# A change to a kernel

A Trainium2 kernel in raw Bass. Each change is traced through the code before it is run; then its result is given, and at the end why.

## The inputs

From the reference program:

~~~python
D_MODEL = 1024
BATCH = 1
SEQ = 128
DEPTH = 4
DEC_BATCH = 1
DEC_SEQ = 128
PAST_LEN = 128
GRID_W = 64
MIXER_KINDS = ('attn', 'mlstm', 'gla')
N_MIXERS = 3
EPS = 1e-6
ATT_HEADS = 16
ATT_KV_HEADS = 4
ATT_GROUP = ATT_HEADS // ATT_KV_HEADS
HEAD_DIM = D_MODEL // ATT_HEADS
WINDOW = 128
Q_BLOCK = 128
ROPE_BASE = 10000.0
MLSTM_HEADS = 8
MLSTM_DK = D_MODEL // MLSTM_HEADS
MLSTM_DV = 2 * D_MODEL // MLSTM_HEADS
MLSTM_CHUNK = 64
CONV_W = 3
GLA_HEADS = 4
GLA_DK = D_MODEL // 2 // GLA_HEADS
GLA_DV = D_MODEL // GLA_HEADS
GLA_GATE_RANK = 16
GLA_TAU = 16.0
GLA_CHUNK = 16
N_EXPERTS = 16
N_GROUPS = 4
EXPERTS_PER_GROUP = N_EXPERTS // N_GROUPS
TOP_K = 2
D_EXPERT = D_MODEL // 2
kernel_name = 'hybrid_dit_attn_mlstm_gla_moe_step'
~~~

The reference program's inputs, by name, type and shape:

~~~text
x_prompt: float32 [1, 128, 1024]
x_sample: float32 [1, 128, 1024]
cache_k_0: float32 [1, 128, 4, 64]
cache_v_0: float32 [1, 128, 4, 64]
state_mlstm_C_1: float32 [1, 2, 8, 256, 128]
state_mlstm_n_1: float32 [1, 2, 8, 128]
state_mlstm_m_1: float32 [1, 2, 8]
state_gla_S_2: float32 [1, 2, 4, 128, 256]
cache_k_3: float32 [1, 128, 4, 64]
cache_v_3: float32 [1, 128, 4, 64]
c: float32 [1, 1024]
c_ctx: float32 [1024]
w_mod: float32 [4, 1024, 6144]
b_mod: float32 [4, 6144]
norm1_g: float32 [4, 1024]
norm2_g: float32 [4, 1024]
final_g: float32 [1024]
router_w: float32 [1024, 16]
router_b: float32 [16]
moe_wg: float32 [4, 16, 1024, 512]
moe_wu: float32 [4, 16, 1024, 512]
moe_wd: float32 [4, 16, 512, 1024]
attn0_w_qkv: float32 [1024, 1536]
attn0_sink: float32 [16]
attn0_w_o: float32 [1024, 1024]
mlstm1_w_in: float32 [1024, 6176]
mlstm1_b_gates: float32 [32]
mlstm1_conv: float32 [3, 2048]
mlstm1_norm_g: float32 [2048]
mlstm1_w_out: float32 [2048, 1024]
gla2_w_in: float32 [1024, 3072]
gla2_w_a1: float32 [2, 1024, 16]
gla2_w_a2: float32 [2, 16, 512]
gla2_b_a: float32 [2, 512]
gla2_norm_g: float32 [1024]
gla2_w_out: float32 [1024, 1024]
attn3_w_qkv: float32 [1024, 1536]
attn3_sink: float32 [16]
attn3_w_o: float32 [1024, 1024]
~~~

## The kernel

This version passes the check below. Parts that the changes do not touch are left out, as marked.

~~~python
from contextlib import ExitStack
import numpy as np
import concourse.bass as bass
from concourse import mybir
F32 = mybir.dt.float32
I32 = mybir.dt.int32
ALU = mybir.AluOpType
ACT = mybir.ActivationFunctionType
AX = mybir.AxisListType
P = 128
D = 1024
T = 128
N2 = 2 * T
KD = D // P
DEPTH = 4
EPS = 1e-6
HEADS, KV, HD = 16, 4, 64
MH, MDK, MDV = 8, 128, 256
GH, GDK, GDV = 4, 128, 256
# ... lines 20 to 25 stand in the diff
NB = T // GB
CONST = {}
def constants():
    cols, at = [], 0
    def add(name, a):
        nonlocal at
        full = np.zeros((P, a.shape[1]), np.float32)
        full[:a.shape[0]] = a
        CONST[name] = (at, at + a.shape[1])
        cols.append(full)
        at += a.shape[1]
    i = np.arange(P)
    add("ident", np.eye(P))
    add("ones", np.ones((P, P)))
# ... lines 40 to 42 left out
    pos = np.where(f[:, None] < half, (i // 64)[None, :], (i % 64)[None, :]).astype(np.float32)
    ang = pos * inv.astype(np.float32)[f % nf][:, None]
# ... lines 45 to 72 left out
    add("code_e", np.broadcast_to(np.tile(np.arange(16.0), 3), (P, 48)))
# ... lines 74 to 78 left out
PR = {"n1": 0, "n2": 32, "fin": 64, "cc": 72, "cl": 80, "mg": 88, "gg": 104, "ba": 112,
      "bm": 128, "conv": 320, "n0": 368}
NPR = 384
def plan_chunks():
    chunks = []
    mod = lambda l, lo, hi: [("mod", l, c) for c in range(lo, hi)]
    chunks += mod(0, 0, 4)
    chunks += [("qkv", 0, 2)] + mod(0, 4, 8) + [("qkv", 0, 0)] + mod(0, 8, 12) + [("qkv", 0, 1)] + mod(1, 0, 8)
    chunks += [("wo", 0, 0), ("wo", 0, 1)]
    for l in range(DEPTH):
        if l == 1:
            for c in range(12):
                chunks += [("min", 1, c)] + (mod(2, c, c + 1) if c < 8 else [])
            chunks += [("c0", 1, 0)] + [("mout", 1, (c, r)) for c in range(2) for r in range(2)]
        if l == 2:
            for c in range(6):
                chunks += [("gin", 2, c)] + (mod(3, 2 * c, 2 * c + 2) if c < 4 else [])
            chunks += [("s0", 2, 0)] + [("gout", 2, c) for c in range(2)]
        if l == 3:
# ... lines 98 to 104 stand in the diff
def mod_count(l, c):
    return 14 * l + c + 1 + (c > 3) + (c > 9)
WARM = (8, 2, 8, 4, 8, 1)
UNITS = [(0, c) for c in range(4, 12)] + [(1, c) for c in range(4)]
# ... lines 109 to 115 left out
STEP = {name: (sem, i + 1) for sem, names in STEPS.items() for i, name in enumerate(names)}
def program(nc, I, O):
    with ExitStack() as ctx:
        def sb(name, shape, dt=F32):
            return ctx.enter_context(nc.sbuf_tensor(name, shape, dt))
        sems = {}
        def S(name):
            name = STEP[name][0] if name in STEP else name
            if name not in sems:
                sems[name] = ctx.enter_context(nc.semaphore(name))
            return sems[name]
        PS = ctx.enter_context(nc.psum_tensor("PS", [P, 8, 512], F32))
        ring = sb("ring", [P, RING, 8, 512])
        CN = sb("consts", [P, NCONST])
        PRM = sb("prm", [P, NPR])
        X = sb("X", [P, KD, N2])
        H = sb("H", [P, KD, N2])
        SQ = sb("SQ", [P, KD, N2])
        RS = sb("RS", [P, 2, N2])
        MC = sb("MC", [P, 2, 96])
        CS = sb("CS", [P, KD, 32])
        RW = sb("RW", [P, KD, NE])
        RB = sb("RB", [P, NE])
        SK = sb("SK", [P, 2, HEADS])
# ... lines 140 to 146 stand in the diff
        def shaped(v, shape):
            if len(shape) == 2:
                return v.rearrange("p (a b) -> p a b", a=shape[0])
            if len(shape) == 3:
# ... lines 151 to 154 left out
        def ar(at, *shape):
            n = int(np.prod(shape))
            assert at + n <= ARN, (at, shape)
            return shaped(arena[:, at:at + n], shape)
        def sq(at, *shape):
            return shaped(SQ[:, :, :].rearrange("p a b -> p (a b)")[:, at:at + int(np.prod(shape))], shape)
        def sm(at, *shape):
            return shaped(small[:, at:at + int(np.prod(shape))], shape)
        def c_(name):
            a, b = CONST[name]
            return CN[:, a:b]
        def prm(name, n, off=0):
            return PRM[:, PR[name] + off:PR[name] + off + n]
        def bank(b, lo=0, hi=512):
            return PS[:, b, lo:hi]
        def mod_col(l, v, k, s):
            j = (v * 8 + k) * 2 + s
            return MC[:, l % 2, j:j + 1]
        def last(ap, n):
            return ap.unsqueeze(len(ap.shape)).broadcast_to(list(ap.shape) + [n])
        def mid(ap, n):
# ... lines 176 to 195 stand in the diff
        KDUP = ar(2560, KV, 3, T)
        KC = ar(4096, 512)
        VL = ar(4608, 256)
        CV = ar(4864, 256)
# ... lines 200 to 213 left out
        mRAW = sq(0, 4, N2)
        mROW = sq(1024, 4, N2)
        mSC, mEM = sm(0, N2), sm(256, N2)
        mAC = sm(512, 2, 40)
        mQS = H[:, :, :].rearrange("p a b -> p (a b)").rearrange("p (d h t) -> p d h t", d=2, h=MH)
# ... lines 219 to 240 left out
        def serial(eng):
            count = {}
            def run(ins, sem):
                sem = STEP[sem][0] if sem in STEP else sem
                ins.then_inc(S(sem), 1)
                count[sem] = count.get(sem, 0) + 1
                eng.wait_ge(S(sem), count[sem])
            return run
        def wait(eng, sem, v):
            if not isinstance(v, int) or v > 0:
                eng.wait_ge(S(sem), v)
        def after(eng, name):
            eng.wait_ge(S(name), STEP[name][1])
        def landed(pe, n, i=0):
            pe.wait_ge(S(f"landed{n % RING}"), 16 * (n // RING + 1) + 16 * i)
            return slot_view(CHUNKS[n][0], n % RING)
        def slot_view(kind, slot):
            v = ring[:, slot].rearrange("p a b -> p (a b)")
            if kind in ("wd", ):
                return v.rearrange("p (k n) -> p k n", k=4)
            if kind == "c0":
                return v.rearrange("p (k n) -> p k n", k=32)
            if kind == "s0":
                return v[:, 0:2048].rearrange("p (k n) -> p k n", k=8)
            return ring[:, slot]
        def used(n):
            kind, l, c = CHUNKS[n]
            a = l // 3
            return {"mod": lambda: ("mod_rows", 12 * l + c + 1),
                    "qkv": lambda: ("a_kv", 2 * a + 2) if c == 2 else ("a_q", 8 * a + 4 * c + 4),
                    "wo": lambda: ("a_y", 8 * a + 4 * c + 4),
                    "min": lambda: [("l_qk", 4 * c + 4), ("l_v", 2 * c - 6), ("l_o", 4 * c - 28)][c // 4],
                    "c0": lambda: ("l_h", MH),
                    "mout": lambda: ("l_y", 4 * c[0] + 4) if c[1] else ("l_y0", c[0] + 1),
# ... lines 275 to 283 stand in the diff
            if kind == "mod":
                return cols(I["w_mod"][l], c)
            if kind == "qkv":
                return cols(I[f"attn{l}_w_qkv"], c)
            if kind == "wo":
                return cols(I[f"attn{l}_w_o"], c)
            if kind == "min":
                return cols(I["mlstm1_w_in"], c)
            if kind == "mout":
                return cols(I["mlstm1_w_out"], c[0], c[1])
            if kind == "gin":
                return cols(I["gla2_w_in"], c)
            if kind == "gout":
                return cols(I["gla2_w_out"], c)
            if kind == "c0":
                return I["state_mlstm_C_1"][0].rearrange("d h (j p) k -> p (d h j) k", p=P)
            if kind == "s0":
                return I["state_gla_S_2"][0].rearrange("d h k v -> k (d h) v")
            return expert_weights(kind, l, c)
        def expert_weights(kind, l, e):
            return I["moe_" + kind][l, bass.ds(e, 1)].rearrange("o (p k) n -> p (o k) n", p=P)
# ... lines 305 to 310 left out
        def _(sp):
            def load(n):
                kind, l, c = CHUNKS[n]
                if n == 1:
                    sp.wait_ge(S("load_p"), 16 * 12)
                    sp.wait_ge(S("load_x"), 32)
                if n >= RING:
                    wait(sp, *used(n - RING))
                sp.dma_start(slot_view(kind, n % RING), src_of(kind, l, c)).then_inc(S(f"landed{n % RING}"), 16)
            n = 0
            for l in range(DEPTH):
                while n < POS["wg", l, 0]:
# ... lines 323 to 326 left out
                sp.wait_ge(S("x"), KD * (2 * l + 2))
                sp.wait_ge(S("out"), (32, 80, 112, 144)[l])
                def weight(j, p, par, i):
                    kind = CHUNKS[n + j][0]
                    sem, count = used(n + j)
                    step = 2
                    slot = (n + j) % RING
                    if j < 2:
                        sp.wait_ge(S(f"landed{slot}"), 16 * ((n + j) // RING + par) + 32 * i)
                        dst = EXTRA[j] if par else slot_view(kind, slot)
# ... lines 337 to 343 stand in the diff
                    for par in range(2):
                        for j in range(6):
                            weight(j, 2 * i + par, par, i)
                n += 3 * NE
                sp.wait_ge(S("table"), l + 1)
                nx = sp.value_load(EXI[0:1, 16:17], min_val=0, max_val=8)
                before = sp.value_load(EXI[0:1, 17:18], min_val=1, max_val=64)
                with sp.If(nx > 0):
                    for j in range(3):
                        wait(sp, *used(n - 6 + 2 * j))
                    with sp.Fori(0, nx) as i:
                        e = sp.value_load(EXI[0:1, bass.ds(i, 1)], min_val=0, max_val=NE - 1)
                        sp.wait_ge(S("x_down"), before + i)
                        for j, w in enumerate(("wg", "wu", "wd")):
                            sp.dma_start(slot_view(w, (n - 6 + 2 * j) % RING), expert_weights(w, l, e)).then_inc(S(f"x_landed{j}"), 16)
                sp.wait_ge(S("x_down"), before + nx)
            sp.wait_ge(S("y_sb"), 4)
            sp.dma_start(O["y_prompt"][0], XR[:, 0]).then_inc(S("out"), 16)
            sp.dma_start(O["y_sample"][0], XR[:, 1]).then_inc(S("out"), 16)
            sp.wait_ge(S("out"), 16 * (4 + 3 + 2 + 2))
            for j in range(2):
                sp.wait_ge(S(f"out_C{j}"), 16 * MH)
        @block.gpsimd
        def _(pool):
# ... lines 368 to 371 left out
            for d in range(2):
                for g in range(2):
                    at = 16 * d + 8 * g
                    pool.dma_start(WGT[:, :, g, 32 * d:32 * d + 8], gates[:, :, at:at + 8]).then_inc(S("load_g"), 16)
                    pool.dma_start(BGT[32 * d:32 * d + 8, g:g + 1],
# ... lines 377 to 382 stand in the diff
            for d in range(2):
                for h in range(MH):
                    r = 8 * d + h
                    pool.tensor_copy(mN0[:, r, 32 * d + h:32 * d + h + 1], prm("n0", 1, r)).then_inc(S("n0"), 1)
            pool.wait_ge(S("x"), KD * 4)
            pool.memset(WA1, 0.0).then_inc(S("pad"), 1)
# ... lines 389 to 398 stand in the diff
            A = nc.scalar.activation
            def load(dst, src, sem):
                act.dma_start(dst, src).then_inc(S(sem), 16)
            load(CN[:, :], I["consts"], "load_c")
# ... lines 403 to 417 left out
            for a, l in enumerate((0, 3)):
# ... lines 419 to 557 left out
            def gla():
                after(act, "g_u")
                run(A(gU, PS[0:64, 4, 0:N2], ACT.Copy), "g_u_sb")
                def qk(m):
                    act.wait_ge(S("g_qk"), m + 1)
                    dst = (gQ if m < 4 else gK)[:, 2 * (m % 4):2 * (m % 4) + 2]
# ... lines 564 to 580 left out
                for i in range(2 * NB):
                    d, blk, lo, hi = gla_block(i)
# ... lines 583 to 592 left out
                for h in range(GH):
                    act.wait_ge(S("g_o"), h + 1)
                    v = bank(h).rearrange("p (j n) -> p j n", j=2)
                    run(A(gOG[:, 2 * h:2 * h + 2], v, ACT.Copy), "g_os")
# ... lines 597 to 600 left out
                run(A(mROW[0:8, 1], PS[0:8, 6, 0:N2], ACT.Sqrt, bias=c_("eps")[0:8], scale=1.0 / GDV), "g_root")
                for i in range(4):
                    act.wait_ge(S("g_s"), i + 1)
                    run(A(gSO[:, 2 * i:2 * i + 2], bank(i).rearrange("p (a b) -> p a b", a=2), ACT.Copy), "g_s_sb")
                for d in range(2):
                    load(O["S"][0, d].rearrange("h k v -> k h v"), gSO[:, 4 * d:4 * d + 4], "out")
            def moe(l):
                act.wait_ge(S("logitT"), l + 1)
                run(A(RT[0:NE, 0:N2], PS[0:NE, 5, 0:N2], ACT.Copy), "logitT_sb")
                run(A(RT[0:1, 480:481], eps1, ACT.Sigmoid), "scalar")
                act.wait_ge(S("logit"), l + 1)
                run(A(RT[:, 256:288], bank(4, 0, 32), ACT.Sigmoid), "score")
                for b in range(4):
                    if l + 1 < DEPTH and b < 3:
                        mod(l + 1, 9 + b)
# ... lines 616 to 645 stand in the diff
                with act.If(nx > 0):
                    with act.Fori(0, nx) as i:
                        act.wait_ge(S("x_up"), before + i)
                        evac(SG[0:64], PS[0:64, 4], ACT.Silu, "x_silu", before + i)
                        act.wait_ge(S("x_down"), before + i + 1)
                        evac(YS[0:64, 0:512], PS[0:64, 4], ACT.Copy, "x_part", before + i)
                        evac(YS[0:64, 512:1024], PS[0:64, 5], ACT.Copy, "x_ys", before + i)
            for c in range(4):
                mod(0, c)
            for l in range(DEPTH):
# ... lines 656 to 663 left out
                moe(l)
            norm(2 * DEPTH)
            for k in range(KD):
                act.wait_ge(S("xn"), KD * 2 * DEPTH + k + 1)
                run(A(H[:, k], H[:, k], ACT.Copy, scale=prm("fin", 1, k)), "h0")
# ... lines 669 to 673 left out
        def _(pe):
            mm, tp = pe.matmul, pe.transpose
            def group(out, pairs, sem=None, first=True, final=True, fill=None):
# ... lines 677 to 681 left out
                if sem:
                    ins.then_inc(S(sem), 1)
# ... lines 684 to 689 left out
            pe.nop().then_inc(S("x_down"), 1)
            pe.nop().then_inc(S("x_scatter"), 1)
# ... lines 692 to 702 left out
            def mod_rows(l, c):
                w = landed(pe, POS["mod", l, c])
                if l or c:
                    before = (l, c - 1) if c else (l - 1, 11)
                    pe.wait_ge(S("mod"), mod_count(*before))
# ... lines 708 to 711 left out
            def mod_cols(l, c):
                pe.wait_ge(S("mod_sb"), 12 * l + c + 1)
                rows = MPW if l and c >= 8 else MP[l]
# ... lines 715 to 717 left out
            def sumsq(n):
                pe.wait_ge(S("mod"), mod_count(0, 3) if n == 0 else mod_count((n + 1) // 2, 7) if n % 2 and n < 7 else mod_count(min(n // 2, 3), 11))
                for k in range(KD):
                    pe.wait_ge(S("sq"), KD * n + k + 1)
# ... lines 722 to 815 left out
            def out_proj(sem, base, n0, src, r):
                for c in range(2):
                    w = landed(pe, n0 + c)
                    for m in range(4 * c, 4 * c + 4):
                        if m >= 4:
                            pe.wait_ge(S("x"), KD * (r + 1) + m - 3)
                        group(bank(m % 4, 0, N2), zip(tile(w, m % 4), [src[:, k] for k in range(KD)]), sem)
            def mlstm():
# ... lines 824 to 877 left out
                pe.wait_ge(S("n0"), 16)
# ... lines 879 to 899 left out
                for h in range(MH):
                    wait(pe, "l_c_sb", h - 1)
                    for j in range(2):
                        at = MDV * h + P * j
# ... lines 904 to 911 left out
                tp(PS[0:16, 4, 128:256], mNS, ident).then_inc(S("l_nT"), 1)
# ... lines 913 to 919 left out
                for h in range(MH):
                    wait(pe, "l_hq", h - 3)
                    for j in range(2):
                        at = MDV * h + P * j
# ... lines 924 to 953 left out
            def gla():
# ... lines 955 to 984 left out
                for i in range(2 * NB):
# ... lines 986 to 989 left out
                    d, blk, lo, hi = gla_block(i)
# ... lines 991 to 1011 left out
                for h in range(GH):
                    for j in range(2):
                        at = GDV * h + P * j
# ... lines 1015 to 1044 left out
            def moe(l):
                n0 = POS["wg", l, 0]
# ... lines 1047 to 1049 left out
                for k in range(KD):
                    h_ready(n, k)
                    ins = mm(PS[0:NE, 5, 0:N2], RW[:, k], H[:, k], start=(k == 0), stop=(k == KD - 1))
                ins.then_inc(S("logitT"), 1)
                for s in range(2):
                    for c in range(2):
                        for k in range(4 * c, 4 * c + 4):
                            ins = tp(bank(2 * s + c, P * (k % 4), P * (k % 4) + P), H[:, k, T * s:T * s + T], ident)
                        ins.then_inc(S("ht"), 1)
                pe.wait_ge(S("logitT_sb"), l + 1)
                for s in range(2):
                    ins = tp(bank(4, NE * s, NE * s + NE), RT[0:NE, T * s:T * s + T], ident[0:NE, 0:NE])
# ... lines 1062 to 1065 left out
                        mod_cols(l + 1, c)
                warm(WARM[3] if l + 1 < DEPTH else WARM[4])
                pe.wait_ge(S("routed"), l + 1)
                M = RT[:, 384:416].rearrange("p (s e) -> p s e", s=2)
# ... lines 1070 to 1096 stand in the diff
                        ins = tp(bank(b, P * f, P * f + P), HID[:, P * f:P * f + P], ident)
                    ins.then_inc(S(sem), 1)
                def down(ws, j, b):
                    for f in range(4):
# ... lines 1101 to 1172 stand in the diff
                mod_rows(0, c)
                mod_cols(0, c)
            for l in range(DEPTH):
                sumsq(2 * l)
# ... lines 1177 to 1187 left out
                moe(l)
            sumsq(2 * DEPTH)
            for c in range(2):
                pe.wait_ge(S("h0"), KD * 2 * DEPTH + 4 * c + 4)
                for s in range(2):
                    for k in range(4 * c, 4 * c + 4):
                        ins = tp(bank(2 * s + c, P * (k % 4), P * (k % 4) + P), H[:, k, T * s:T * s + T], ident)
                    ins.then_inc(S("yT"), 1)
        @block.vector
        def _(v):
# ... lines 1198 to 1204 stand in the diff
                v.wait_ge(S("xT"), b + 1)
                for k in (2 * b, 2 * b + 1):
                    run(v.tensor_copy(X[:, k], bank(b, N2 * (k % 2), N2 * (k % 2) + N2)), "x")
            v.wait_ge(S("load_b"), 48)
            def mod(l, c):
# ... lines 1210 to 1212 left out
                if c in (3, 9):
                    vec, g = (1, "n1") if c == 3 else (4, "n2")
                    mv = m[:, 8 * vec:8 * vec + 8]
                    run(stt(mv, mv, 1.0, last(prm(g, 8, 8 * l), 2), ALU.add, ALU.mult), "mod")
            def norm(n, l=None, vec=None):
# ... lines 1218 to 1220 left out
                def xn(k):
                    tt(H[:, k], X[:, k], RS[:, 1], ALU.mult).then_inc(S("xn"), 1)
                xn(0)
                for k in range(KD):
                    if k + 1 < KD:
                        xn(k + 1)
                    if l is not None:
                        v.wait_ge(S("xn"), KD * n + k + 1)
                        ts(H[:, k, T:N2], H[:, k, T:N2], mod_col(l, vec + 1, k, 1), mod_col(l, vec, k, 1), ALU.mult, ALU.add).then_inc(S("h1"), 1)
            def residual(sem, base, l, vec, src):
                for m in range(KD):
                    if sem:
                        v.wait_ge(S(sem), base + m + 1)
                    y = src(m)
                    stt(X[:, m, 0:T], y[:, 0:T], mod_col(l, vec, m, 0), X[:, m, 0:T], ALU.mult, ALU.add)
                    stt(X[:, m, T:N2], y[:, T:N2], mod_col(l, vec, m, 1), X[:, m, T:N2], ALU.mult, ALU.add).then_inc(S("x"), 1)
# ... lines 1237 to 1278 left out
            def mlstm():
# ... lines 1280 to 1290 left out
                def both(dst, src, init, op1, ones_=ones):
                    for d in range(2):
                        for s in range(2):
                            rows = slice(32 * d, 32 * d + 8)
# ... lines 1295 to 1363 left out
            def gla():
# ... lines 1365 to 1385 left out
                def diff(i):
                    d, blk, lo, hi = gla_block(i)
# ... lines 1388 to 1396 left out
                for i in range(2 * NB):
                    if i + 1 < 2 * NB:
                        diff(i + 1)
                    d, blk, lo, hi = gla_block(i)
# ... lines 1401 to 1439 left out
            def moe(l):
                def two(at, n=NE):
                    return RT[:, at:at + 2 * n].rearrange("p (s e) -> p s e", s=2)
                def flat(at, n):
                    return RT[:, at:at + n]
                def go(ins, sem="dve"):
                    run(ins, sem)
                sc, sel, M, cmb, rk = two(256), two(288), two(384), two(416), two(448)
# ... lines 1448 to 1451 left out
                lo = RT[:, 528:544].rearrange("p (g a) -> p g a", a=2)
# ... lines 1453 to 1462 left out
                def best(src, prio, n, out, s0):
                    mx, eq = flat(s0, 2), flat(s0 + 8, 2 * n).rearrange("p (s e) -> p s e", s=2)
# ... lines 1465 to 1467 left out
                    go(v.tensor_reduce(mx, eq, AX.X, ALU.max))
                    go(tt(out, eq, last(mx, n), ALU.is_equal))
                gm = flat(572, 8).rearrange("p (s g) -> p s g", s=2)
                best(t1.rearrange("p (s g) -> p s g", s=2), c_("gprio"), NG, gm, 600)
                big = flat(584, 8)
                go(ts(big, flat(572, 8), 1.0, 1e30, ALU.subtract, ALU.mult))
                sg = RT[:, 288:320].rearrange("p (g e) -> p g e", e=EPG)
                go(tt(sg, sg, last(flat(572, 8), EPG), ALU.mult))
                go(tt(sg, sg, last(big, EPG), ALU.add))
                oh1, oh2 = two(640), two(672)
                best(sel, c_("prio"), NE, oh1, 720)
                if l + 1 < DEPTH:
                    mod(l + 1, 10)
                go(stt(sel, oh1, -2e30, sel, ALU.mult, ALU.add))
                best(sel, c_("prio"), NE, oh2, 720)
                go(tt(M, oh1, oh2, ALU.add), "routed")
                if l + 1 < DEPTH:
                    mod(l + 1, 11)
                go(tt(cmb, M, sc, ALU.mult))
                ws = flat(800, 2)
                go(v.tensor_reduce(ws, cmb, AX.X, ALU.add))
                go(v.reciprocal(ws, ws))
# ... lines 1490 to 1508 stand in the diff
                def by_k(hid):
# ... lines 1510 to 1546 stand in the diff
                    go(v.memset(cum, 0.0), "dve")
                go(ts(fx[:, 17:18], cum, 1.0, None, ALU.add), "dve")
# ... lines 1549 to 1564 stand in the diff
                with v.If(nx > 0):
# ... lines 1566 to 1586 stand in the diff
                v.wait_ge(S("x_scatter"), before + nx)
                residual(None, 0, l, 5, lambda m: bank(m // 2, N2 * (m % 2), N2 * (m % 2) + N2))
            for c in range(4):
                mod(0, c)
            for l in range(DEPTH):
# ... lines 1592 to 1596 left out
                moe(l)
# ... lines 1598 to 1617 left out
~~~

## The check

Each version is built for the chip and then run in the instruction-level simulator with its race detector on. The run must end, and the outputs must be finite and agree with the reference within bounds. A version can fail by a data race, a semaphore race, a deadlock, NaN or inf, wrong values, a read of memory that it has not written, or a refusal by the build. The simulator fills memory that was never written with NaN and refuses most reads of bytes that still belong to an earlier tile.

## Change 1, to the kernel above

~~~diff
--- before.py
+++ after.py
@@ -20,6 +20,7 @@
 NE, NG, EPG = 16, 4, 4
 FE = 512
 SLOTS = 64
+DENSE = 4 * T
 NPAIR = NE // 2
 RING = 6
 GB = 32
@@ -98,7 +99,7 @@
             chunks += [("qkv", 3, c) for c in (2, 0, 1)] + [("wo", 3, c) for c in range(2)]
         if l + 1 < DEPTH:
             chunks += mod(l + 1, 8, 12)
-        chunks += [(w, l, p + NPAIR * e) for p in range(NPAIR) for w in ("wg", "wu", "wd") for e in range(2)]
+        chunks += [(w, l, 2 * p + e) for p in range(NPAIR) for w in ("wg", "wu", "wd") for e in range(2)]
     return chunks
 CHUNKS = plan_chunks()
 POS = {chunk: n for n, chunk in enumerate(CHUNKS)}
@@ -140,7 +141,7 @@
         WGT = sb("WGT", [P, KD, 2, 40])
         BGT = sb("BGT", [40, 2])
         M0 = sb("M0", [40, 2])
-        EXI = sb("EXI", [1, 24], I32)
+        EXI = sb("EXI", [1, 48], I32)
         small = sb("small", [P, 640])
         ARN = 17800
         arena = sb("arena", [P, ARN])
@@ -176,20 +177,24 @@
             return ap.unsqueeze(1).broadcast_to([ap.shape[0], n, ap.shape[1]])
         ident, ones = c_("ident"), c_("ones")
         BANKS = ((4, 5), (6, 7))
+        GBANK = (0, 1, 2, 3, 6, 7, 4, 5)
         XR = ar(0, 2, 1024)
         PT = ar(4096, 3, P)
-        HT = ar(0, 2, 1024)
-        XG = ar(3072, KD, P)
-        SG = ar(4096, FE)
-        HID = ar(4608, FE)
-        HTS = ar(5120, FE // P, P)
-        WTS = ar(2048, 2, 320)
-        YS = ar(6144, 1024)
-        PB = ar(7168, 2, 2, SLOTS)
-        WB = ar(7424, 2, 2, SLOTS)
-        RT = ar(7680, 1920)
+        XD = ar(0, KD, DENSE + SLOTS)
+        SG = ar(4608, FE)
+        HID = ar(5120, FE)
+        HTS = ar(5632, FE // P, P)
+        WTS = ar(6144, 2, N2)
+        WB = ar(6656, 2, 2, SLOTS)
+        RT = ar(6912, 1920)
+        HT = sq(0, 2, 1024)
+        XG = sq(0, 2, KD, P)
+        hflat = H[:, :, :].rearrange("p a b -> p (a b)")
+        YS = hflat[:, 0:1024]
+        PD = hflat[:, 0:1024].rearrange("p (s q) -> p s q", s=2)
+        PLACE = hflat[:, 1024:1536]
         EXTRA = [ar(9608 + 4096 * e, 8, 512) for e in range(2)]
-        MPW = ar(6144, 512)
+        MPW = ar(8832, 512)
         MP = [ar(16000, 512), ar(16000, 512), ar(12288, 512), ar(15360, 512)]
         QT = ar(0, 8, N2)
         KR = ar(2048, 2, N2)
@@ -275,9 +280,9 @@
                     "gin": lambda: ("g_qk", 4 * c + 4) if c < 2 else ("g_v", 2 * c - 2) if c < 4 else ("g_r", 4 * c - 12),
                     "s0": lambda: ("g_o", GH),
                     "gout": lambda: ("g_y", 4 * c + 4),
-                    "wg": lambda: ("up", 2 * (NPAIR * l + c % NPAIR) + 1),
-                    "wu": lambda: ("up", 2 * (NPAIR * l + c % NPAIR) + 2),
-                    "wd": lambda: ("down", 2 * (NPAIR * l + c % NPAIR) + 2)}[kind]()
+                    "wg": lambda: ("up", 2 * (NPAIR * l + c // 2) + 1),
+                    "wu": lambda: ("up", 2 * (NPAIR * l + c // 2) + 2),
+                    "wd": lambda: ("down", 2 * (NPAIR * l + c // 2) + 2)}[kind]()
         def src_of(kind, l, c):
             def cols(w, j, r=0):
                 return w.rearrange("(k p) n -> p k n", p=P)[:, 8 * r:8 * r + 8, 512 * j:512 * j + 512]
@@ -337,7 +342,7 @@
                     else:
                         sp.wait_ge(S(sem), count - step + step * par + 2 * step * i)
                         dst = slot_view(kind, slot)
-                    sp.dma_start(dst, expert_weights(kind, l, p + NPAIR * (j % 2))).then_inc(S(f"landed{slot}"), 16)
+                    sp.dma_start(dst, expert_weights(kind, l, 2 * p + j % 2)).then_inc(S(f"landed{slot}"), 16)
                 for j in range(6):
                     weight(j, 1, 1, 0)
                 with sp.Fori(1, NPAIR // 2) as i:
@@ -377,6 +382,23 @@
                                    I["mlstm1_b_gates"][at:at + 8].rearrange("(h o) -> h o", o=1)).then_inc(S("load_g"), 16)
                 pool.dma_start(M0[32 * d:32 * d + 8, 1:2], I["state_mlstm_m_1"][0, d].rearrange("(h o) -> h o", o=1)).then_inc(S("load_g"), 16)
             pool.dma_start(RW[:], I["router_w"].rearrange("(k p) n -> p k n", p=P)).then_inc(S("load_g"), 16)
+            def moe(l):
+                n0 = NPAIR * l
+                pool.wait_ge(S("ht"), 4 * (l + 1))
+                pool.tensor_copy(PLACE[:, 0:N2], c_("slot1")).then_inc(S("place"), 1)
+                pool.tensor_scalar(PLACE[:, N2:DENSE], c_("slot1"), float(N2), None, ALU.add).then_inc(S("place"), 1)
+                pool.memset(XD[:, :, DENSE:DENSE + SLOTS], 0.0).then_inc(S("place"), 1)
+                pool.wait_ge(S("place"), 3 * (l + 1))
+                pool.wait_ge(S("offs"), l + 1)
+                pool.wait_ge(S("xd_act"), 4 * (l + 1))
+                pool.wait_ge(S("xd_dve"), 4 * (l + 1))
+                for p in range(NPAIR):
+                    if p >= 2:
+                        pool.wait_ge(S("up"), 2 * (n0 + p) - 2)
+                    for e in range(2):
+                        at = pool.value_load(EXI[0:1, 18 + 2 * p + e:19 + 2 * p + e], min_val=0, max_val=DENSE)
+                        pool.tensor_copy(XG[:, p % 2, :, SLOTS * e:SLOTS * e + SLOTS], XD[:, :, bass.ds(at, SLOTS)]).then_inc(S("xg"), 1)
+            moe(0)
             pool.wait_ge(S("x"), KD * 3)
             pool.memset(mN0, 0.0).then_inc(S("pad"), 1)
             pool.wait_ge(S("pad"), 5)
@@ -389,10 +411,13 @@
             pool.wait_ge(S("pad"), 6)
             for d in range(2):
                 pool.dma_start(WA1[:, :, 32 * d:32 * d + 16], I["gla2_w_a1"][d].rearrange("(k p) n -> p k n", p=P)).then_inc(S("load_a"), 16)
+            moe(1)
             pool.wait_ge(S("x"), KD * 5)
             pool.wait_ge(S("out"), 80)
             for d in range(2):
                 pool.dma_start(WA2[32 * d:32 * d + 16, :], I["gla2_w_a2"][d]).then_inc(S("load_a2"), 16)
+            moe(2)
+            moe(3)
         @block.scalar
         def _(act):
             run = serial(act)
@@ -616,30 +641,29 @@
                     act.wait_ge(S("ht"), 4 * l + b + 1)
                     rows = HT[:, b // 2].rearrange("t (k p) -> t p k", k=KD)[:, 64 * (b % 2):64 * (b % 2) + 64]
                     run(A(rows, bank(b).rearrange("t (p k) -> t p k", k=KD), ACT.Copy), "ht_sb")
+                for j in range(0, KD, 2):
+                    act.wait_ge(S("gather"), KD * l + j + 1)
+                    run(A(XD[:, j, 0:DENSE], bank(GBANK[j]), ACT.Copy), "xd_act")
                 def evac(dst, src, func, sem, value):
                     A(dst, src, func).then_inc(S(sem), 1)
                     act.wait_ge(S(sem), value)
-                def wts(n, par, b):
-                    act.wait_ge(S("turn_w"), n + 1)
-                    evac(WTS[:, par, 0:N2 + 1], bank(b, 0, N2 + 1), ACT.Copy, "wts", n + 1)
-                def pair(n, par, more=True):
+                def pair(n, par):
                     here = BANKS[par]
                     act.wait_ge(S("up"), 2 * n + 1)
                     evac(SG, bank(here[0]), ACT.Silu, "silu", n + 1)
-                    if more:
-                        wts(n + 1, 1 - par, here[1])
+                    act.wait_ge(S("turn_w"), n + 1)
+                    evac(WTS[:, par], bank(here[1], 0, N2), ACT.Copy, "wts", n + 1)
                     for j in range(2):
                         act.wait_ge(S("down"), 2 * n + j + 1)
                         evac(YS[:, 512 * j:512 * j + 512], bank(here[j]), ACT.Copy, "ys", 2 * n + j + 1)
                 n0 = NPAIR * l
-                wts(n0, 0, BANKS[0][0])
                 pair(n0, 0)
                 pair(n0 + 1, 1)
                 with act.Fori(1, NPAIR // 2 - 1) as i:
                     pair(2 * i + n0, 0)
                     pair(2 * i + (n0 + 1), 1)
                 pair(n0 + 6, 0)
-                pair(n0 + 7, 1, False)
+                pair(n0 + 7, 1)
                 act.wait_ge(S("table"), l + 1)
                 nx = act.value_load(EXI[0:1, 16:17], min_val=0, max_val=8)
                 before = act.value_load(EXI[0:1, 17:18], min_val=1, max_val=64)
@@ -1070,27 +1094,24 @@
                 mm(bank(5, 0, NE), c_("lt"), M[:, 0], start=True, stop=True)
                 mm(bank(5, NE, 2 * NE), c_("lt"), M[:, 1], start=True, stop=False)
                 mm(bank(5, NE, 2 * NE), ones, M[:, 0], start=False, stop=True)
-                mm(PS[0:1, 5, 32:48], ones[:, 0:1], M[:, 0], start=True, stop=False)
-                mm(PS[0:1, 5, 32:48], ones[:, 0:1], M[:, 1], start=False, stop=True).then_inc(S("rank"), 1)
+                mm(bank(5, 32, 48), ones, M[:, 0], start=True, stop=False)
+                mm(bank(5, 32, 48), ones, M[:, 1], start=False, stop=True).then_inc(S("rank"), 1)
                 pe.wait_ge(S("ht_sb"), 4 * (l + 1))
-                def pick(out, rows, onehot, first, final):
-                    return mm(out, rows, onehot, start=first, stop=final, skip_group_check=True)
-                def gather(banks, sem, rows=P):
-                    for k in range(KD):
-                        for s in range(2):
-                            ins = pick(bank(banks[k // 4], P * (k % 4), P * (k % 4) + rows), HT[:, s, P * k:P * k + P],
-                                       PB[:, s].rearrange("p e t -> p (e t)")[:, 0:rows], s == 0, s == 1)
+                def gather():
+                    for s in range(2):
+                        pe.wait_ge(S("pd"), 2 * l + s + 1)
+                        for k in range(KD):
+                            ins = mm(bank(GBANK[k]), HT[:, s, P * k:P * k + P], PD[:, s], start=(s == 0), stop=(s == 1), skip_group_check=True)
+                            if s:
+                                ins.then_inc(S("gather"), 1)
+                def turn_w(b, sem):
+                    for s in range(2):
+                        ins = tp(bank(b, T * s, T * s + T), WB[:, s].rearrange("p e t -> p (e t)"), ident)
                     ins.then_inc(S(sem), 1)
-                def turn_w(b, sem, rows=P):
-                    for s in range(2):
-                        tp(PS[0:rows, b, T * s:T * s + T], PB[:, s].rearrange("p e t -> p (e t)")[:, 0:rows], ident)
-                    for s in range(2):
-                        ins = mm(PS[0:rows, b, N2:N2 + 1], WB[:, s].rearrange("p e t -> p (e t)")[:, 0:rows], ones[:, 0:1], start=(s == 0), stop=(s == 1))
-                    ins.then_inc(S(sem), 1)
-                def up(ws, b, sem):
+                def up(xg, ws, b, sem):
                     for k in range(KD):
                         for e, w in enumerate(ws):
-                            ins = mm(PS[64 * e:64 * e + 64, b, :], XG[:, k, 64 * e:64 * e + 64], w[:, k], start=(k == 0), stop=(k == KD - 1))
+                            ins = mm(PS[64 * e:64 * e + 64, b, :], xg[:, k, 64 * e:64 * e + 64], w[:, k], start=(k == 0), stop=(k == KD - 1))
                     ins.then_inc(S(sem), 1)
                 def turn_h(b, sem):
                     for f in range(4):
@@ -1101,72 +1122,68 @@
                         for e, w in enumerate(ws):
                             ins = mm(PS[64 * e:64 * e + 64, b, :], HTS[:, f, 64 * e:64 * e + 64], w[:, f, 512 * j:512 * j + 512], start=(f == 0), stop=(f == 3))
                     return ins
-                def scatter(par, sem, first=False, rows=P):
-                    for t in range(8):
-                        ins = pick(bank(t // 2, N2 * (t % 2), N2 * (t % 2) + N2), YS[0:rows, P * t:P * t + P], WTS[0:rows, par, 0:N2],
-                                   first and t % 2 == 0, True)
-                    ins.then_inc(S(sem), 1)
-                def pair(n, par, i, first=False, more=True):
-                    here, there = BANKS[par], BANKS[1 - par]
+                def scatter(par, tiles, first=False, rows=P):
+                    for t in tiles:
+                        ins = mm(bank(t // 2, N2 * (t % 2), N2 * (t % 2) + N2), YS[0:rows, P * t:P * t + P], WTS[0:rows, par],
+                                 start=first and t % 2 == 0, stop=True, skip_group_check=True)
+                    return ins
+                def pair(n, par, i):
+                    here = BANKS[par]
+                    first = isinstance(i, int) and i == 0
+                    opens = isinstance(i, int) and i == 1
                     pe.wait_ge(S("xg"), 2 * n + 2)
                     for g in range(2):
                         ws = [landed(pe, n0 + 2 * g + e, i) for e in range(2)]
-                        up(EXTRA if g == 0 and par else ws, here[g], "up")
+                        up(XG[:, par], EXTRA if g == 0 and par else ws, here[g], "up")
                     if not first:
                         pe.wait_ge(S("ys"), 2 * n)
-                        scatter(1 - par, "scatter", first=(isinstance(i, int) and i == 1))
+                        scatter(1 - par, range(4), opens)
                     pe.wait_ge(S("hid"), n + 1)
                     turn_h(here[0], "turn_h")
-                    if more:
-                        pe.wait_ge(S("pw"), 8 * n + 16)
-                        turn_w(here[1], "turn_w")
-                        gather(there, "gather")
+                    pe.wait_ge(S("pw"), 4 * n + 4)
+                    turn_w(here[1], "turn_w")
+                    if not first:
+                        scatter(1 - par, range(4, 8), opens).then_inc(S("scatter"), 1)
                     pe.wait_ge(S("hts"), n + 1)
                     ws = [landed(pe, n0 + 4 + e, i) for e in range(2)]
                     down(ws, 0, here[0]).then_inc(S("down"), 1)
-                    if more:
-                        pe.wait_ge(S("wts"), n + 2)
+                    pe.wait_ge(S("wts"), n + 1)
                     down(ws, 1, here[1]).then_inc(S("down"), 1)
                 q0 = NPAIR * l
                 if l + 1 < DEPTH:
                     pe.wait_ge(S("mod"), mod_count(l + 1, 11))
                 warm(WARM[5])
-                pe.wait_ge(S("pw"), 8 * q0 + 4)
-                gather(BANKS[1], "gather")
-                pe.wait_ge(S("pw"), 8 * (q0 + 1))
-                turn_w(BANKS[0][0], "turn_w")
-                pe.wait_ge(S("wts"), q0 + 1)
-                pair(q0, 0, 0, first=True)
+                gather()
+                pair(q0, 0, 0)
                 pair(q0 + 1, 1, 1)
                 with pe.Fori(1, NPAIR // 2 - 1) as i:
                     pair(2 * i + q0, 0, 2 * i)
                     pair(2 * i + (q0 + 1), 1, 2 * i + 1)
                 pair(q0 + 6, 0, 6)
-                pair(q0 + 7, 1, 7, more=False)
+                pair(q0 + 7, 1, 7)
                 pe.wait_ge(S("ys"), 2 * (q0 + 8))
-                scatter(1, "scatter")
+                scatter(1, range(8)).then_inc(S("scatter"), 1)
                 pe.wait_ge(S("table"), l + 1)
                 nx = pe.value_load(EXI[0:1, 16:17], min_val=0, max_val=8)
                 before = pe.value_load(EXI[0:1, 17:18], min_val=1, max_val=64)
                 with pe.If(nx > 0):
                     with pe.Fori(0, nx) as i:
-                        pe.wait_ge(S("x_pw"), before + i)
-                        gather((6, 7), "x_gather", 64)
-                        turn_w(5, "x_turn_w", 64)
+                        pe.wait_ge(S("x_pw"), 2 * before + 2 * i + 1)
+                        turn_w(5, "x_turn_w")
                         pe.wait_ge(S("x_xg"), before + i)
                         pe.wait_ge(S("x_wts"), before + i)
                         for j in range(2):
                             pe.wait_ge(S(f"x_landed{j}"), 16 * before + 16 * i)
-                            up([slot_view("wg", (n0 + 42 + 2 * j) % RING)], 4 + j, ("x_up", "x_up2")[j])
+                            up(XG[:, 0], [slot_view("wg", (n0 + 42 + 2 * j) % RING)], 4 + j, ("x_up", "x_up2")[j])
                         pe.wait_ge(S("x_hid"), before + i)
                         turn_h(6, "x_turn_h")
                         pe.wait_ge(S("x_hts"), before + i)
                         pe.wait_ge(S("x_landed2"), 16 * before + 16 * i)
-                        down([slot_view("wd", (n0 + 46) % RING)], 0, 4)
-                        down([slot_view("wd", (n0 + 46) % RING)], 1, 5).then_inc(S("x_down"), 1)
-                        pe.wait_ge(S("scatter"), q0 + 8)
+                        ws = [slot_view("wd", (n0 + 46) % RING)]
+                        down(ws, 0, 4)
+                        down(ws, 1, 5).then_inc(S("x_down"), 1)
                         pe.wait_ge(S("x_ys"), before + i)
-                        scatter(0, "x_scatter", rows=64)
+                        scatter(0, range(8), rows=64).then_inc(S("x_scatter"), 1)
             for c in range(4):
                 if c == 0:
                     pe.wait_ge(S("x"), 8)
@@ -1198,7 +1215,7 @@
             run = serial(v)
             tt, ts, stt = v.tensor_tensor, v.tensor_scalar, v.scalar_tensor_tensor
             run(v.memset(PT, 0.0), "zero_rows")
-            v.nop().then_inc(S("x_p"), 3)
+            v.nop().then_inc(S("x_pw"), 1)
             after(v, "prmT")
             run(v.tensor_copy(PRM[:, :], bank(4, 0, NPR)), "prm")
             for b in range(4):
@@ -1490,19 +1507,31 @@
                 go(tt(cmb, cmb, last(ws, NE), ALU.mult))
                 v.wait_ge(S("rank"), l + 1)
                 go(stt(rk, bank(5, 0, 2 * NE).rearrange("p (s e) -> p s e", s=2), 1.0, M, ALU.add, ALU.mult))
-                cnt = RT[0:1, 804:820]
-                go(v.tensor_copy(cnt, PS[0:1, 5, 32:48]))
+                cnt, cum_e, off = RT[:, 804:820], RT[:, 976:992], RT[:, 992:1008]
+                go(v.tensor_copy(cnt, bank(5, 32, 48)))
+                go(v.tensor_tensor_scan(cum_e, ones[:, 0:16], cnt, 0.0, ALU.mult, ALU.add))
+                go(tt(off, cum_e, cnt, ALU.subtract))
+                pos, at = two(1840), two(1880)
+                go(tt(at, M, mid(off, 2), ALU.mult))
+                go(tt(pos, rk, at, ALU.add))
+                far, near = RT[:, 1872:1874], RT[:, 1874:1876]
+                go(v.tensor_reduce(far, pos, AX.X, ALU.max))
+                go(v.tensor_reduce(near, pos, AX.X, ALU.add))
+                go(tt(near, near, far, ALU.subtract))
+                v.wait_ge(S("place"), 3 * (l + 1))
+                for s in range(2):
+                    go(ts(PD[:, s], PLACE, far[:, s:s + 1], None, ALU.is_equal))
+                    go(stt(PD[:, s], PLACE, near[:, s:s + 1], PD[:, s], ALU.is_equal, ALU.add), "pd")
+                go(v.tensor_copy(EXI[0:1, 18:34], off[0:1]), "offs")
                 S1 = c_("slot1")
-                def slots(e, s, y, lo, weighted):
+                def slots(e, s, y, lo):
                     r, c = [t[:, s, e:e + 1] if isinstance(e, int) else t[:, s, bass.ds(e, 1)] for t in (rk, cmb)]
-                    if weighted:
-                        return ts(WB[:, s, y], lo, r, c, ALU.is_equal, ALU.mult)
-                    return ts(PB[:, s, y], lo, r, None, ALU.is_equal)
+                    return ts(WB[:, s, y], lo, r, c, ALU.is_equal, ALU.mult)
                 def weights(p, n):
                     wait(v, "turn_w", n)
-                    for j in range(8):
-                        slots(p + NPAIR * (j // 2 % 2), j % 2, j // 2 % 2, S1[:, 0:SLOTS], j >= 4).then_inc(S("pw"), 1)
-                    v.wait_ge(S("pw"), 8 * n + 8)
+                    for j in range(4):
+                        slots(2 * p + j // 2, j % 2, j // 2, S1[:, 0:SLOTS]).then_inc(S("pw"), 1)
+                    v.wait_ge(S("pw"), 4 * n + 4)
                 def copy(dst, src, sem, value):
                     v.tensor_copy(dst, src).then_inc(S(sem), 1)
                     v.wait_ge(S(sem), value)
@@ -1510,37 +1539,34 @@
                     return hid.rearrange("s (k q) -> s q k", k=FE // P)
                 def row(x):
                     return x.rearrange("s (q k) -> s q k", k=FE // P)
-                def xg(n, banks):
-                    v.wait_ge(S("gather"), n + 1)
-                    for j in range(2):
-                        copy(XG[:, 4 * j:4 * j + 4], bank(banks[j]).rearrange("p (k t) -> p k t", k=4), "xg", 2 * n + j + 1)
-                def pair(n, par, more=True):
-                    here, there = BANKS[par], BANKS[1 - par]
+                def pair(n, par):
+                    here = BANKS[par]
                     v.wait_ge(S("up"), 2 * n + 2)
                     v.wait_ge(S("silu"), n + 1)
-                    v.wait_ge(S("wts"), n + 1)
-                    stt(by_k(HID), row(SG), WTS[:, par, N2:N2 + 1], row(bank(here[1])), ALU.mult, ALU.mult).then_inc(S("hid"), 1)
+                    tt(by_k(HID), row(SG), row(bank(here[1])), ALU.mult).then_inc(S("hid"), 1)
                     v.wait_ge(S("hid"), n + 1)
                     v.wait_ge(S("turn_h"), n + 1)
                     copy(HTS, bank(here[0]).rearrange("p (f t) -> p f t", f=4), "hts", n + 1)
-                    if more:
-                        xg(n + 1, there)
                 n0 = NPAIR * l
+                for j in range(1, KD, 2):
+                    v.wait_ge(S("gather"), KD * l + j + 1)
+                    go(v.tensor_copy(XD[:, j, 0:DENSE], bank(GBANK[j])), "xd_dve")
                 weights(0, n0)
-                xg(n0, BANKS[1])
-                weights(1, n0 + 1)
                 fl, cu = RT[0:1, 832:880], RT[0:1, 880:928]
                 for b in range(3):
-                    go(ts(RT[0:1, 832 + 16 * b:848 + 16 * b], cnt, 64.0 * (b + 1), None, ALU.is_gt), "dve")
+                    go(ts(RT[0:1, 832 + 16 * b:848 + 16 * b], cnt[0:1], 64.0 * (b + 1), None, ALU.is_gt), "dve")
                 go(v.tensor_tensor_scan(cu, ones[0:1, 0:48], fl, 0.0, ALU.mult, ALU.add), "dve")
                 go(tt(fl, fl, cu, ALU.mult), "dve")
                 eq = RT[0:1, 1024:1408].rearrange("p (j i) -> p j i", j=8)
                 ec = RT[0:1, 1408:1792].rearrange("p (j i) -> p j i", j=8)
                 go(tt(eq, mid(fl, 8), last(c_("j1")[0:1], 48), ALU.is_equal), "dve")
-                fx = RT[0:1, 1792:1816]
-                for j, code in enumerate(("code_e", "code_b")):
-                    go(tt(ec, eq, mid(c_(code)[0:1], 8), ALU.mult), "dve")
-                    go(v.tensor_reduce(fx[:, 8 * j:8 * j + 8], ec, AX.X, ALU.add), "dve")
+                fx = RT[0:1, 1792:1834]
+                first = RT[0:1, 928:976]
+                go(tt(first.rearrange("p (b e) -> p b e", b=3), c_("code_b")[0:1].rearrange("p (b e) -> p b e", b=3), mid(off[0:1], 3), ALU.add), "dve")
+                for at, code in ((0, c_("code_e")[0:1]), (8, c_("code_b")[0:1]), (34, first)):
+                    go(tt(ec, eq, mid(code, 8), ALU.mult), "dve")
+                    go(v.tensor_reduce(fx[:, at:at + 8], ec, AX.X, ALU.add), "dve")
+                go(v.tensor_copy(EXI[0:1, 34:42], fx[:, 34:42]), "dve")
                 go(v.tensor_copy(fx[:, 16:17], cu[:, 47:48]), "dve")
                 cum = sm(632, 8)[0:1, 0:1]
                 if l == 0:
@@ -1549,16 +1575,17 @@
                 go(tt(cum, cum, cu[:, 47:48], ALU.add), "dve")
                 go(v.tensor_copy(EXI[0:1, 0:18], fx[:, 0:18]), "table")
                 pair(n0, 0)
+                weights(1, n0 + 1)
+                pair(n0 + 1, 1)
                 weights(2, n0 + 2)
-                pair(n0 + 1, 1)
-                weights(3, n0 + 3)
                 with v.Fori(1, NPAIR // 2 - 1) as i:
                     pair(2 * i + n0, 0)
+                    weights(2 * i + 1, 2 * i + (n0 + 1))
+                    pair(2 * i + (n0 + 1), 1)
                     weights(2 * i + 2, 2 * i + (n0 + 2))
-                    pair(2 * i + (n0 + 1), 1)
-                    weights(2 * i + 3, 2 * i + (n0 + 3))
                 pair(n0 + 6, 0)
-                pair(n0 + 7, 1, False)
+                weights(7, n0 + 7)
+                pair(n0 + 7, 1)
                 nx = v.value_load(EXI[0:1, 16:17], min_val=0, max_val=8)
                 before = v.value_load(EXI[0:1, 17:18], min_val=1, max_val=64)
                 v.wait_ge(S("scatter"), n0 + 8)
@@ -1566,21 +1593,18 @@
                     with v.Fori(0, nx) as i:
                         e = v.value_load(EXI[0:1, bass.ds(i, 1)], min_val=0, max_val=NE - 1)
                         lo = v.value_load(EXI[0:1, bass.ds(i + 8, 1)], min_val=64, max_val=192)
+                        at = v.value_load(EXI[0:1, bass.ds(i + 34, 1)], min_val=0, max_val=DENSE)
                         v.wait_ge(S("x_scatter"), before + i)
-                        for j in range(4):
-                            ins = slots(e, j % 2, 0, S1[:, bass.ds(lo, SLOTS)], j >= 2).then_inc(S("x_p" if j < 3 else "x_pw"), 1)
-                            if j < 3:
-                                v.wait_ge(S("x_p"), 4 * before + 4 * i + j)
-                            else:
-                                v.wait_ge(S("x_pw"), before + i)
+                        slots(e, 0, 0, S1[:, bass.ds(lo, SLOTS)]).then_inc(S("x_pw"), 1)
+                        v.wait_ge(S("x_pw"), 2 * before + 2 * i)
+                        slots(e, 1, 0, S1[:, bass.ds(lo, SLOTS)]).then_inc(S("x_pw"), 1)
+                        v.wait_ge(S("x_pw"), 2 * before + 2 * i + 1)
+                        copy(XG[:, 0, :, 0:SLOTS], XD[:, :, bass.ds(at, SLOTS)], "x_xg", before + i)
                         v.wait_ge(S("x_turn_w"), before + i)
-                        copy(WTS[0:64, 0, 0:N2 + 1], PS[0:64, 5, 0:N2 + 1], "x_wts", before + i)
-                        v.wait_ge(S("x_gather"), before + i)
-                        for j, (sem, count) in enumerate((("x_p", 4 * before + 4 * i + 3), ("x_xg", before + i))):
-                            copy(XG[:, 4 * j:4 * j + 4, 0:64], bank(6 + j).rearrange("p (k t) -> p k t", k=4)[:, :, 0:64], sem, count)
+                        copy(WTS[0:64, 0], PS[0:64, 5, 0:N2], "x_wts", before + i)
                         v.wait_ge(S("x_up2"), before + i)
                         v.wait_ge(S("x_silu"), before + i)
-                        stt(by_k(HID[0:64]), row(SG[0:64]), WTS[0:64, 0, N2:N2 + 1], row(PS[0:64, 5]), ALU.mult, ALU.mult).then_inc(S("x_hid"), 1)
+                        tt(by_k(HID[0:64]), row(SG[0:64]), row(PS[0:64, 5]), ALU.mult).then_inc(S("x_hid"), 1)
                         v.wait_ge(S("x_hid"), before + i)
                         v.wait_ge(S("x_turn_h"), before + i)
                         copy(HTS[:, :, 0:64], bank(6).rearrange("p (f t) -> p f t", f=4)[:, :, 0:64], "x_hts", before + i)
~~~

### Trace

1. Hunks in order.
- `DENSE = 512`. Chunks, `used` and `weight` pair experts 2p and 2p+1.
- `EXI` grows to 48. The arena is re-laid: `XD`, `SG`, `HID`, `HTS`, `WTS`, `WB`, `RT`, `MPW`. `HT` and `XG` move to `SQ`; `YS`, `PD` and `PLACE` move to `H`.
- Pool gains `moe(l)`, with semaphores `place` and `xg`.
- ACT copies even `XD` rows, and `wts` moves inside `pair`.
- PE: `rank` covers all partitions; one dense `gather` in 8 banks; `turn_w` without the weight column; split `scatter`; new extra loop.
- DVE: the `x_pw` seed, offsets, `PD`, `offs`, odd `XD` rows, a `weights` of 4, an `at` table and new extra-loop counts.

2. Layout. `XD` is 8*576 = 4608, ending at 4608. `SG` ends at 5120, `HID` 5632, `HTS` 6144, `WTS` 6656, `WB` 6912, `RT` 8832 and `MPW` 9344, below `EXTRA` at 9608. Inside `RT`, `first` is 928-976, `cum_e` to 992, `off` to 1008, `eq` and `ec` 1024-1792, `fx` to 1834, `pos` 1840-1872, `far`/`near` to 1876, and `at` 1880-1912 of 1920. Nothing overlaps. `EXI` uses 0-17, 18-33 and 34-41 of 48.

3. Expert pairing. Chunk positions stay 6p plus kind order. `weight(j, 2*i + par, ...)` loads expert `2 * p + j % 2`; `used` divides c by 2, so c = 0, 1 give pair 0 and c = 14, 15 give pair 7. `slots(2 * p + j // 2, ...)` and `EXI[18 + 2p + e]` name the same experts. Consistent.

4. Dense positions. `rk` is M*(rank+1); `off` is the exclusive prefix of `cnt`, now on every partition because `ones` is the full stationary operand. `pos` lies in 1..512, two nonzero per token, so `far` is the max and `near` is the sum minus it. `PLACE` is `slot1` beside `slot1`+256; `slot1` reaches column 256, since `lo` may be 192 with 64 slots. With `slot1` counting from 1 as rank+1 demands, `PD` is one-hot over 512 columns, the total being 256 tokens times 2. A slice at `at` ≤ 512 ends at 576, the width of `XD`; its tail is memset to 0. A window holding another expert's rows gets zero in `WB`. The combine weight left `HID` but sits in `WB` as `c`, so it is applied once.

5. Does `HT` in `SQ` collide with `XG` in `SQ`? Pool writes `XG` after `xd_act` 4(l+1) and `xd_dve` 4(l+1). Those copies follow all eight `gather` increments, the last after every read of `HT`. Closed. `XG[p % 2]` for p ≥ 2 waits `up` 2(n0+p)-2: for p=2, n0=0 that is 2, both ups of pair 0; for p=7 it is 12, the ups through pair 5.

6. Could the `xg` count of 2n+2 be met by a later copy? The Trainium skill says a Pool core may begin the next instruction early, but an instruction completes only when all eight cores are done. Each core keeps its order, so copy N completes before N+1. The consumer is PE, behind the semaphore, and no Pool copy reads `XG`. Pool's read of `XD` is behind `place`, `xd_act` and `xd_dve`.

7. `H` reuse. Pool writes `PLACE` after `ht` 4(l+1), which on PE comes after the router matmuls and all transposes. DVE writes `PD` after `place` 3(l+1), hence also after those. `YS` overlays `PD`: ACT's first `ys` waits `down`, later on PE than `gather`, and the skill states matmuls complete in program order. The next norm writes `H` only after `x`, behind the last scatter.

8. Gather banks 0,1,2,3,6,7,4,5. Banks 0-3 held the transposes, drained before `ht_sb` 4(l+1). Bank 5 is read for `rk` and `cnt` before DVE's first `pd`. Bank 4 is read by ACT before `routed`. Banks 6 and 7 may carry modulation work; PE waits `mod` for chunk 11 first. For s=0 each bank starts; for s=1 it accumulates into all 512 columns. ACT reads banks 0,2,6,4 and DVE 1,3,7,5, each after its own k+1 increment, while PE is on other banks. `up` into bank 4 waits `xg`, so every copy is finished.

9. Pair n=0 by hand. PE: ups to banks 4 and 5. ACT: silu from 4, then waits `turn_w` 1. DVE: `hid` after `up` 2 and `silu` 1. PE: `turn_h` into 4 after `hid` 1; `pw` 4 from `weights(0, 0)`; `turn_w` into 5, whose reader `hid` is done. ACT `wts` 1; DVE `hts` 1; PE down into 4, then after `wts` 1 down into 5. DVE then runs `weights(1, 1)`, waiting `turn_w` 1, which PE has passed. No cycle.
Pair 1: `ys` 2, scatter tiles 0-3 start banks 0 and 1, tiles 4-7 start 2 and 3; each odd tile meets cleared bits and overwrites. `WTS[0]` is read while ACT writes `WTS[1]`. `YS` is rewritten only after `down` of pair 1, later than both scatter halves.
The loop i=1,2 does weights 3,4,5,6 and pairs 2-5; pair 6, weights 7 and pair 7 follow. `pw` ends at 4n+4 = 32 and `scatter` at 7+1 = 8. Both match their waits.

10. Extra loop, first trip with `before` = 1. The nop leaves `x_pw` at 1; the two slots make 2 and 3, waited as 2*1 and 2*1+1, and PE waits 3. The second trip gives 4 and 5. `x_xg` and `x_wts` give 1 each. Bank 5: `turn_w`, `x_wts` copy, then up behind `x_wts`. The removed `scatter` wait on PE is covered by DVE's `scatter` n0+8 before any `x_pw`. `at` is `off` plus `lo`, with flagged counts above `lo`, so it stays below 512.

11. Pool ordering. `moe(0)` stands before the wait `x` 24, which only arrives after that MoE, so `mN0` is not newly delayed. `WA1` and its DMA run before `moe(1)`, at x ≥ 32. `WA1` must outlive norms that fill all of `SQ` and `H`, so it is not there; whether it sits in an arena gap that old MoE buffers spared (2688-3072) is in the left-out lines. Which arena bytes the mixers' outgoing DMAs read is left out as well.

12. Legality. Pool touches only SBUF. Pool's `value_load` at a register offset resembles DVE's existing use; 64 unrolled loads draw on registers, on which the Trainium skill does not say.

13. Weighing. No printed line yields a fault. The riskiest new access is Pool's `XG` write over `HT`, closed by `pool.wait_ge(S("xd_act"), 4 * (l + 1))` and its `xd_dve` twin. What remains is unprinted arena placement, so the forecast is a pass with moderate reserve.

Verdict before the run: it passes the check (chance of passing: 70 in 100).

### Result

The version passed the check. It also gave the right result on a Trainium2 chip.

## Why change 1 passed

A near version deadlocked:

~~~text
DeadlockException: Deadlock detected!
simulate(): machine quiescent with 10 timeline(s) still parked — deadlock:
  Core 0: DVE waits for an instruction of its own.
  The program has branches, so an instruction said to be still to come may never run.
  Core 0: DVE is stuck at I-13449 (FusedRegOps, just before kernel.py:1528): x_pw (Sem232) is 1 and must be >= 2. DVE I-13006 (TensorScalarPtr, kernel.py:1528) adds 1 on each pass of its loop, and DVE is stuck in that loop at I-13449; 1 more instruction would add to it.
[cut]
~~~

From that version to this one:

~~~diff
--- before.py
+++ after.py
@@ -1105,7 +1105,7 @@
                             if s:
                                 ins.then_inc(S("gather"), 1)
-                def turn_w(b, sem, rows=P):
+                def turn_w(b, sem):
                     for s in range(2):
-                        ins = tp(PS[0:rows, b, T * s:T * s + T], WB[:, s].rearrange("p e t -> p (e t)")[:, 0:rows], ident)
+                        ins = tp(bank(b, T * s, T * s + T), WB[:, s].rearrange("p e t -> p (e t)"), ident)
                     ins.then_inc(S(sem), 1)
                 def up(xg, ws, b, sem):
@@ -1170,5 +1170,5 @@
                     with pe.Fori(0, nx) as i:
                         pe.wait_ge(S("x_pw"), 2 * before + 2 * i + 1)
-                        turn_w(5, "x_turn_w", 64)
+                        turn_w(5, "x_turn_w")
                         pe.wait_ge(S("x_xg"), before + i)
                         pe.wait_ge(S("x_wts"), before + i)
@@ -1216,4 +1216,5 @@
             tt, ts, stt = v.tensor_tensor, v.tensor_scalar, v.scalar_tensor_tensor
             run(v.memset(PT, 0.0), "zero_rows")
+            v.nop().then_inc(S("x_pw"), 1)
             after(v, "prmT")
             run(v.tensor_copy(PRM[:, :], bank(4, 0, NPR)), "prm")
~~~

The easiest place to break is the extra-expert loop's count on `x_pw`. The diff removes the old `x_p` seed of 3 and makes two `slots` writes per trip, waited on as `2 * before + 2 * i` and `2 * before + 2 * i + 1`.

`before` is at least 1, because the table stores `cum` plus 1, and `cum` starts at 0. The first trip therefore waits for 2 and then 3, while its own writes supply only two increments. The line `v.nop().then_inc(S("x_pw"), 1)` gives the missing one: 1, then 2, then 3. After k earlier trips the count is 2k+1 and `before + i` is k+1, so the next write reaches `2 * before + 2 * i` exactly. The seed thus serves later layers too.

The near version lacks that line. Its message says `x_pw` is 1 and must be at least 2, with DVE stuck inside the loop at I-13449. One `slots` write has raised 0 to 1. The second write, which could add more, stands behind the wait. The counts come from the code, and the deciding rule is that an in-order queue cannot pass a wait that only its own later instruction can meet. The message confirms it. The near version's other difference, 64 against 128 rows in the extra `turn_w`, touches no count. This version passed in the simulator, and its result on the chip was right.

The trace in hindsight. The forecast was right. Step 10 decided it: "The nop leaves `x_pw` at 1; the two slots make 2 and 3", which match the waits for 2 and 3, and 4 and 5 on the second trip. No step on the counts or the ordering proved false. Step 12 misdescribes one access: Pool's `value_load` reads fixed `EXI` columns, and the register offset is in the `XD` slice of the copy that follows; the forecast did not rest on it.

Step 4 rested on left-out lines for `slot1` counting from 1, and step 8 guessed that banks 6 and 7 may carry modulation work. Step 11 left open where `WA1` lies and which arena bytes outgoing DMAs read; step 12 left open the registers for Pool's 64 loads. The build, the check and the chip result show that none of these spoiled this version, though the left-out lines remain unseen.

To carry over. When a loop's semaphore changes from one increment per trip to two and its waits are scaled by a running count, recompute the value before the first trip and check that the seed makes the first self-wait reachable.
